# Ordering of Pool padding memsets and upfront casts at the start of the windowed-attention block

A Trainium2 kernel in raw Bass, reviewed for correctness before it was run.

## The reference

~~~python
import jax, jax.numpy as jnp
from jax import lax
import numpy as np
D_MODEL = 1024
BATCH = 1
SEQ = 1024
DEPTH = 2
GRID_W = 64
CTX_LEN = 256
N_MOD = 6
EPS = 1e-6
ROPE_BASE = 10000.0
QBLK = 128
NEG_INF = -1e30
A_HEADS = 12
A_NOPE = 64
A_ROPE = 32
A_QK = A_NOPE + A_ROPE
A_V = 64
A_Q_LORA = 256
A_KV_LORA = 128
A_IN = A_Q_LORA + A_KV_LORA + A_ROPE
B_GROUPS = 4
B_GDIM = 64
B_WIDTH = B_GROUPS * B_GDIM
EVEN_IN = A_IN + B_WIDTH
EVEN_MIX = A_HEADS * A_V + B_WIDTH
C_HEADS = 12
C_KV_HEADS = 4
C_GROUP = C_HEADS // C_KV_HEADS
C_HDIM = 64
C_WINDOW = 128
C_QW = C_HEADS * C_HDIM
C_KW = C_KV_HEADS * C_HDIM
D_GROUPS = 4
D_GDIM = 64
D_WIDTH = D_GROUPS * D_GDIM
D_WINDOWS = (2, 4, 8, 16)
ODD_IN = C_QW + 2 * C_KW + D_WIDTH
ODD_MIX = C_QW + D_WIDTH
D_FF = 2816
CONV_W = 3
N_EVEN = (DEPTH + 1) // 2
N_ODD = DEPTH // 2
kernel_name = 'hybrid_mla_fnet_swa_pool_dit'
def rmsnorm(x, g):
    xf = x.astype(jnp.float32)
    y = xf * lax.rsqrt(jnp.mean(xf * xf, axis=-1, keepdims=True) + EPS)
    return (y * g.astype(jnp.float32)).astype(x.dtype)
def modulate(u, shift, scale):
    return u * (1 + scale) + shift
def axial_rope_tables(rows, rot_dim, dtype):
    n_freq = rot_dim // 4
    inv = ROPE_BASE ** (-jnp.arange(n_freq, dtype=jnp.float32) / n_freq)
    row = jnp.broadcast_to(jnp.arange(rows, dtype=jnp.float32)[:, None], (rows, GRID_W)).reshape(-1)
    col = jnp.broadcast_to(jnp.arange(GRID_W, dtype=jnp.float32)[None, :], (rows, GRID_W)).reshape(-1)
    ang = jnp.concatenate([row[:, None] * inv, col[:, None] * inv], axis=-1)
    return jnp.cos(ang).astype(dtype), jnp.sin(ang).astype(dtype)
def apply_rope(x, cos, sin):
    h = x.shape[-1] // 2
    x1, x2 = x[..., :h], x[..., h:]
    cs, sn = cos[None, :, None, :], sin[None, :, None, :]
    return jnp.concatenate([x1 * cs - x2 * sn, x1 * sn + x2 * cs], axis=-1)
def attend_grouped(q, k, v, scale, sink=None):
    s = jnp.einsum('bqkgd,bskd->bkgqs', q, k).astype(jnp.float32) * scale
    if sink is not None:
        sk = jnp.broadcast_to(sink.astype(jnp.float32)[None, :, :, None, None], s.shape[:-1] + (1,))
        s = jnp.concatenate([s, sk], axis=-1)
    p = jax.nn.softmax(s, axis=-1)[..., :k.shape[1]].astype(v.dtype)
    return jnp.einsum('bkgqs,bskd->bqkgd', p, v)
def latent_dense_attention(q, k, v, k_ctx, v_ctx, scale):
    B, L, H, dq = q.shape
    nb = L // QBLK
    n_ctx = k_ctx.shape[1]
    qb = jnp.moveaxis(q.reshape(B, nb, QBLK, H, dq), 1, 0)
    def block(qi):
        s = jnp.concatenate([jnp.einsum('bqhd,bchd->bhqc', qi, k_ctx),
                             jnp.einsum('bqhd,bkhd->bhqk', qi, k)], axis=-1).astype(jnp.float32) * scale
        p = jax.nn.softmax(s, axis=-1).astype(v.dtype)
        return (jnp.einsum('bhqc,bchd->bqhd', p[..., :n_ctx], v_ctx)
                + jnp.einsum('bhqk,bkhd->bqhd', p[..., n_ctx:], v))
    o = lax.map(block, qb)
    return jnp.moveaxis(o, 0, 1).reshape(B, L, -1)
def window_attention(q, k, v, k_ctx, v_ctx, sink, scale):
    B, L = q.shape[:2]
    nb = L // QBLK
    n_ctx = k_ctx.shape[1]
    span = 3 * QBLK
    pad = ((0, 0), (QBLK, QBLK), (0, 0), (0, 0))
    k_pad, v_pad = jnp.pad(k, pad), jnp.pad(v, pad)
    qb = jnp.moveaxis(q.reshape((B, nb, QBLK) + q.shape[2:]), 1, 0)
    rel = jnp.arange(span)[None, :] - QBLK - jnp.arange(QBLK)[:, None]
    band = jnp.abs(rel) <= C_WINDOW
    sink_col = jnp.broadcast_to(sink.astype(jnp.float32)[None, :, :, None, None], (B, C_KV_HEADS, C_GROUP, QBLK, 1))
    def block(args):
        i, qi = args
        start = i * QBLK
        ki = lax.dynamic_slice_in_dim(k_pad, start, span, axis=1)
        vi = lax.dynamic_slice_in_dim(v_pad, start, span, axis=1)
        key_pos = start - QBLK + jnp.arange(span)
        valid = band & ((key_pos >= 0) & (key_pos < L))[None, :]
        s_ctx = jnp.einsum('bqkgd,bckd->bkgqc', qi, k_ctx).astype(jnp.float32) * scale
        s_win = jnp.einsum('bqkgd,bskd->bkgqs', qi, ki).astype(jnp.float32) * scale
        s_win = jnp.where(valid, s_win, NEG_INF)
        p = jax.nn.softmax(jnp.concatenate([s_ctx, s_win, sink_col], axis=-1), axis=-1).astype(v.dtype)
        return (jnp.einsum('bkgqc,bckd->bqkgd', p[..., :n_ctx], v_ctx)
                + jnp.einsum('bkgqs,bskd->bqkgd', p[..., n_ctx:n_ctx + span], vi))
    o = lax.map(block, (jnp.arange(nb), qb))
    return jnp.moveaxis(o, 0, 1).reshape(B, L, C_QW)
def fourier_mix(u, w_f):
    B, L, _ = u.shape
    z = u.reshape(B, L, B_GROUPS, B_GDIM).astype(jnp.float32)
    z = jnp.fft.fft2(z, axes=(1, 3), norm='ortho').real.astype(u.dtype)
    return jnp.einsum('blgc,gcd->blgd', z, w_f).reshape(B, L, B_WIDTH)
def multiscale_pool(u, w_p, p_scale):
    B, L, _ = u.shape
    z = u.reshape(B, L, D_GROUPS, D_GDIM).astype(jnp.float32)
    cs = jnp.concatenate([jnp.zeros((B, 1, D_GROUPS, D_GDIM), jnp.float32), jnp.cumsum(z, axis=1)], axis=1)
    t = jnp.arange(L)[:, None]
    half = jnp.asarray(D_WINDOWS, jnp.int32)[None, :] // 2
    lo = jnp.clip(t - half, 0, L)
    hi = jnp.clip(t + half, 0, L)
    grp = jnp.arange(D_GROUPS)[None, :]
    win_sum = cs[:, hi, grp, :] - cs[:, lo, grp, :]
    mean = win_sum / (hi - lo).astype(jnp.float32)[None, :, :, None]
    pooled = (mean - z).astype(u.dtype)
    y = jnp.einsum('blgc,gcd->blgd', pooled, w_p).reshape(B, L, D_WIDTH)
    return y * p_scale
def mla_keys_values(h, ckv_g, w_ukv, k_g):
    B, L, _ = h.shape
    ckv = h[..., A_Q_LORA:A_Q_LORA + A_KV_LORA]
    k_rope = h[..., A_Q_LORA + A_KV_LORA:A_IN]
    kv = (rmsnorm(ckv, ckv_g) @ w_ukv).reshape(B, L, A_HEADS, A_NOPE + A_V)
    k = jnp.concatenate([kv[..., :A_NOPE], jnp.broadcast_to(k_rope[:, :, None, :], (B, L, A_HEADS, A_ROPE))], axis=-1)
    return rmsnorm(k, k_g), kv[..., A_NOPE:]
def mla_queries(h, cq_g, w_uq, q_g):
    B, L, _ = h.shape
    q = (rmsnorm(h[..., :A_Q_LORA], cq_g) @ w_uq).reshape(B, L, A_HEADS, A_QK)
    return rmsnorm(q, q_g)
def rope_tail(x, cos, sin):
    return jnp.concatenate([x[..., :A_NOPE], apply_rope(x[..., A_NOPE:], cos, sin)], axis=-1)
def even_mixer(u_ctx, u_lat, w_in, cq_g, ckv_g, w_uq, w_ukv, q_g, k_g, w_f, w_out, cos, sin, ctx_out):
    scale = A_QK ** -0.5
    B, L, _ = u_lat.shape
    h_ctx = u_ctx @ w_in
    h_lat = u_lat @ w_in
    k_ctx, v_ctx = mla_keys_values(h_ctx, ckv_g, w_ukv, k_g)
    k_lat, v_lat = mla_keys_values(h_lat, ckv_g, w_ukv, k_g)
    q_lat = rope_tail(mla_queries(h_lat, cq_g, w_uq, q_g), cos, sin)
    k_lat = rope_tail(k_lat, cos, sin)
    o_lat = latent_dense_attention(q_lat, k_lat, v_lat, k_ctx, v_ctx, scale)
    y_lat = jnp.concatenate([o_lat, fourier_mix(h_lat[..., A_IN:], w_f)], axis=-1) @ w_out
    y_ctx = None
    if ctx_out:
        Bc, C, _ = u_ctx.shape
        q_ctx = mla_queries(h_ctx, cq_g, w_uq, q_g)[:, :, :, None, :]
        o_ctx = attend_grouped(q_ctx, k_ctx, v_ctx, scale).reshape(Bc, C, -1)
        y_ctx = jnp.concatenate([o_ctx, fourier_mix(h_ctx[..., A_IN:], w_f)], axis=-1) @ w_out
    return y_ctx, y_lat
def gqa_keys_values(h, k_g):
    B, L, _ = h.shape
    k = rmsnorm(h[..., C_QW:C_QW + C_KW].reshape(B, L, C_KV_HEADS, C_HDIM), k_g)
    v = h[..., C_QW + C_KW:C_QW + 2 * C_KW].reshape(B, L, C_KV_HEADS, C_HDIM)
    return k, v
def gqa_queries(h, q_g):
    B, L, _ = h.shape
    return rmsnorm(h[..., :C_QW].reshape(B, L, C_HEADS, C_HDIM), q_g)
def odd_mixer(u_ctx, u_lat, w_in, q_g, k_g, sink, w_p, p_scale, w_out, cos, sin, ctx_out):
    scale = C_HDIM ** -0.5
    B, L, _ = u_lat.shape
    h_ctx = u_ctx @ w_in
    h_lat = u_lat @ w_in
    k_ctx, v_ctx = gqa_keys_values(h_ctx, k_g)
    k_lat, v_lat = gqa_keys_values(h_lat, k_g)
    q_lat = apply_rope(gqa_queries(h_lat, q_g), cos, sin).reshape(B, L, C_KV_HEADS, C_GROUP, C_HDIM)
    k_lat = apply_rope(k_lat, cos, sin)
    o_lat = window_attention(q_lat, k_lat, v_lat, k_ctx, v_ctx, sink, scale)
    y_lat = jnp.concatenate([o_lat, multiscale_pool(h_lat[..., C_QW + 2 * C_KW:], w_p, p_scale)], axis=-1) @ w_out
    y_ctx = None
    if ctx_out:
        Bc, C, _ = u_ctx.shape
        q_ctx = gqa_queries(h_ctx, q_g).reshape(Bc, C, C_KV_HEADS, C_GROUP, C_HDIM)
        o_ctx = attend_grouped(q_ctx, k_ctx, v_ctx, scale, sink).reshape(Bc, C, C_QW)
        y_ctx = jnp.concatenate([o_ctx, multiscale_pool(h_ctx[..., C_QW + 2 * C_KW:], w_p, p_scale)], axis=-1) @ w_out
    return y_ctx, y_lat
def conv_ffn(u, w_up, conv_w, conv_b, w_down):
    h = u @ w_up
    hp = jnp.pad(h, ((0, 0), (1, 1), (0, 0)))
    h = hp[:, :-2] * conv_w[0] + hp[:, 1:-1] * conv_w[1] + hp[:, 2:] * conv_w[2] + conv_b
    return (jax.nn.silu(h[..., :D_FF]) * h[..., D_FF:]) @ w_down
def setup_inputs(seed: int = 0) -> dict:
    key = jax.random.key(seed)
    ks = iter(jax.random.split(key, 32))
    D = D_MODEL
    def nrm(shape, scale):
        return jax.random.normal(next(ks), shape, jnp.float32) * scale
    def gain(shape):
        return 1.0 + nrm(shape, 0.02)
    return {
        'x': nrm((BATCH, SEQ, D), 1.0),
        'c': nrm((BATCH, D), 1.0),
        'ctx': nrm((BATCH, CTX_LEN, D), 1.0),
        'c_ctx': nrm((D,), 1.0),
        'mod_w': nrm((DEPTH, D, N_MOD * D), 0.5 * D ** -0.5),
        'mod_b': nrm((DEPTH, N_MOD * D), 0.01),
        'norm1_g': gain((DEPTH, D)),
        'norm2_g': gain((DEPTH, D)),
        'mla_w_in': nrm((N_EVEN, D, EVEN_IN), D ** -0.5),
        'mla_cq_g': gain((N_EVEN, A_Q_LORA)),
        'mla_ckv_g': gain((N_EVEN, A_KV_LORA)),
        'mla_w_uq': nrm((N_EVEN, A_Q_LORA, A_HEADS * A_QK), A_Q_LORA ** -0.5),
        'mla_w_ukv': nrm((N_EVEN, A_KV_LORA, A_HEADS * (A_NOPE + A_V)), A_KV_LORA ** -0.5),
        'mla_q_g': gain((N_EVEN, A_QK)),
        'mla_k_g': gain((N_EVEN, A_QK)),
        'fnet_w': nrm((N_EVEN, B_GROUPS, B_GDIM, B_GDIM), B_GDIM ** -0.5),
        'even_w_out': nrm((N_EVEN, EVEN_MIX, D), EVEN_MIX ** -0.5),
        'win_w_in': nrm((N_ODD, D, ODD_IN), D ** -0.5),
        'win_q_g': gain((N_ODD, C_HDIM)),
        'win_k_g': gain((N_ODD, C_HDIM)),
        'win_sink': nrm((N_ODD, C_KV_HEADS, C_GROUP), 0.5),
        'pool_w': nrm((N_ODD, D_GROUPS, D_GDIM, D_GDIM), D_GDIM ** -0.5),
        'pool_scale': 0.5 + nrm((N_ODD, D_WIDTH), 0.1),
        'odd_w_out': nrm((N_ODD, ODD_MIX, D), ODD_MIX ** -0.5),
        'ffn_up': nrm((DEPTH, D, 2 * D_FF), D ** -0.5),
        'ffn_conv_w': nrm((DEPTH, CONV_W, 2 * D_FF), CONV_W ** -0.5),
        'ffn_conv_b': nrm((DEPTH, 2 * D_FF), 0.01),
        'ffn_down': nrm((DEPTH, D_FF, D), D_FF ** -0.5),
    }
def reference(x, c, ctx, c_ctx, mod_w, mod_b, norm1_g, norm2_g,
              mla_w_in, mla_cq_g, mla_ckv_g, mla_w_uq, mla_w_ukv, mla_q_g, mla_k_g, fnet_w, even_w_out,
              win_w_in, win_q_g, win_k_g, win_sink, pool_w, pool_scale, odd_w_out,
              ffn_up, ffn_conv_w, ffn_conv_b, ffn_down):
    rows = x.shape[1] // GRID_W
    cos_a, sin_a = axial_rope_tables(rows, A_ROPE, x.dtype)
    cos_w, sin_w = axial_rope_tables(rows, C_HDIM, x.dtype)
    h_ctx = ctx
    for i in range(DEPTH):
        ctx_out = i < DEPTH - 1
        j = i // 2
        m_lat = jnp.split((jax.nn.silu(c) @ mod_w[i] + mod_b[i])[:, None, :], N_MOD, axis=-1)
        m_ctx = jnp.split(jax.nn.silu(c_ctx) @ mod_w[i] + mod_b[i], N_MOD, axis=-1)
        u_lat = modulate(rmsnorm(x, norm1_g[i]), m_lat[0], m_lat[1])
        u_ctx = modulate(rmsnorm(h_ctx, norm1_g[i]), m_ctx[0], m_ctx[1])
        if i % 2 == 0:
            y_ctx, y_lat = even_mixer(u_ctx, u_lat, mla_w_in[j], mla_cq_g[j], mla_ckv_g[j], mla_w_uq[j], mla_w_ukv[j],
                                      mla_q_g[j], mla_k_g[j], fnet_w[j], even_w_out[j], cos_a, sin_a, ctx_out)
        else:
            y_ctx, y_lat = odd_mixer(u_ctx, u_lat, win_w_in[j], win_q_g[j], win_k_g[j], win_sink[j],
                                     pool_w[j], pool_scale[j], odd_w_out[j], cos_w, sin_w, ctx_out)
        x = x + m_lat[2] * y_lat
        x = x + m_lat[5] * conv_ffn(modulate(rmsnorm(x, norm2_g[i]), m_lat[3], m_lat[4]),
                                    ffn_up[i], ffn_conv_w[i], ffn_conv_b[i], ffn_down[i])
        if ctx_out:
            h_ctx = h_ctx + m_ctx[2] * y_ctx
            h_ctx = h_ctx + m_ctx[5] * conv_ffn(modulate(rmsnorm(h_ctx, norm2_g[i]), m_ctx[3], m_ctx[4]),
                                                ffn_up[i], ffn_conv_w[i], ffn_conv_b[i], ffn_down[i])
    return x
_drawn_inputs = setup_inputs
def setup_inputs(seed=0):
    import zlib
    import numpy as np
    out = dict(_drawn_inputs(seed))
    spreads = {}
    factors = {'ctx': 3.727,
     'mod_b': 4.363,
     'norm1_g': 8.0,
     'norm2_g': 6.51,
     'mla_cq_g': 8.0,
     'mla_ckv_g': 8.0,
     'mla_q_g': 8.0,
     'mla_k_g': 8.0,
     'win_q_g': 8.0,
     'win_k_g': 8.0,
     'win_sink': 8.0,
     'pool_scale': 4.642,
     'ffn_conv_b': 8.0}
    for name, (base, spread) in spreads.items():
        noise = np.random.default_rng([zlib.crc32(name.encode()), seed]).standard_normal(out[name].shape)
        drawn = base * np.exp(spread * noise) if base else spread * noise
        out[name] = __import__('jax').numpy.asarray(drawn.astype(out[name].dtype))
    for name, factor in factors.items():
        out[name] = (out[name] * factor).astype(out[name].dtype)
    return out
~~~

## The kernel before

This version failed with a data race:

~~~text
RaceCondition: Serialization hazard (Pool instruction with Q7 core 0 writing SBUF partitions 64-79 then Pool instruction with Q7 core 4 writing SBUF partitions 64-79): the earlier instruction is Pool instruction #234 and engine Pool is only synchronized with Pool instructions through #229 when the current instruction issues; two Q7 cores both reading, or both writing, the same 16 SBUF partitions at the same time can corrupt data and hang the Pool engine (seen on trn2 hardware). Make the Pool engine wait for the earlier instruction's completion before it issues the current one.
Earlier instruction:
I-9264 :  PL Memset out=[dt.bfloat16@part87_8972_set+81920:[[1280, 64], [1, 1280]]] mode=Const constant=0  update:S[h1_pad]++1
Current instruction:
I-9266 :  PL TensorCopy wait:S[h1_hi]>=1 out=[dt.bfloat16@part81_8966_set:[[2048, 128], [1, 512]]] in=[dt.float32@h1_stage_h0_8978_set:[[512, 128], [1, 512]]]  update:S[h1_cast]++1
~~~

Parts that the change does not touch are left out, as marked.

~~~python
from contextlib import ExitStack, contextmanager
from itertools import count
import numpy as np
import concourse.bass as bass
from concourse import mybir
F32 = mybir.dt.float32
BF16 = mybir.dt.bfloat16
F32R = mybir.dt.float32r
ALU = mybir.AluOpType
ACT = mybir.ActivationFunctionType
AX_X = mybir.AxisListType.X
ds = bass.ds
P = 128
D = 1024
KT = D // P
SEQ, CTX = 1024, 256
T = SEQ + CTX
GRID_W = 64
DEPTH = 2
N_MOD = 6
EPS = 1e-6
BANK = 512
CH = [(0, 512), (512, 1024), (1024, 1280)]
STREAMS = [(0, SEQ, 0), (SEQ, T, 1)]
A_HEADS, A_NOPE, A_ROPE, A_V = 12, 64, 32, 64
A_QK = A_NOPE + A_ROPE
A_SCALE = A_QK ** -0.5
C_HEADS, C_KV, C_HD = 12, 4, 64
C_GROUP = C_HEADS // C_KV
C_SCALE = C_HD ** -0.5
D_FF = 2816
FT = D_FF // P
MASKED = -1e30
C_IDENT, C_ONES, C_BONES, C_R0, C_R1, C_SEL, C_GE, C_LE, C_COSC, C_SINC = [i * P for i in range(10)]
N_CONST = 10 * P
(W_MODB, W_NG, W_CQG, W_CKVG, W_G0, W_G1, W_SINK, W_PS, W_FN, W_PW) = np.cumsum(
    [0, 192, 4 * KT * 2, 2, 1, 2, 2, 12, 2, 256]).tolist()
N_SMALL = W_PW + 256
# ... lines 39 to 90 left out
def program(nc, a, out):
    ctx = ExitStack()
    with ctx:
        def sb(name, shape, dt=F32):
            return ctx.enter_context(nc.sbuf_tensor(name, shape, dt))
        held = []
        def sem(name):
            held.append(nc.alloc_semaphore(name))
# ... lines 99 to 103 left out
        X = sb("X", [P, KT, T])
# ... lines 105 to 113 left out
        PS = ctx.enter_context(nc.psum_tensor("PS", [P, 8 * BANK], F32))
        BASE = -(-nc.sbuf_base // 32) * 32
        ARENA = (nc.sbuf_usable_end - BASE) // 4
        parts = count()
        O_ACC = ARENA - T
        O_SQ = ARENA - 4 * T
# ... lines 120 to 133 left out
        def input_and_mods(norm, rhs, take):
            GROUPS, GW = DEPTH * N_MOD * D // (4 * BANK), 4 * BANK
            TILES = 6
            LATER = (GROUPS - 1) * KT
# ... lines 138 to 140 left out
            W = [big(at + b * D, KT, P) for b in range(2)]
# ... lines 142 to 144 left out
            R = W0[:2] + [big(O_H + 6 * T - GW, GW), big(at, GW), big(at + GW, GW), big(at + 2 * GW, GW)]
# ... lines 146 to 150 left out
            MB, CB = [6, 3, 6, 6, 6, 6], 7
            slot = [i % 5 if i < 15 else 2 + (i - 15) % 4 for i in range(LATER)]
            turns = {(0, KT): 0, (1, 0): 1, (1, 4): 2, (2, 3): 3, (3, 4): 4, (4, 5): 5}
            AHEAD = {17: 2, 22: 3, 29: 4, 36: 5}
# ... lines 155 to 325 left out
        def split_norm(tag, layer, which, n, uh, ul, lnb, tt1, end=ARENA):
            chunks = [c for c in CH if c[0] < n]
            streams = [x for x in STREAMS if x[0] < n]
            s = {n_: nc.alloc_semaphore(tag + n_) for n_ in ("sq", "sum", "acc", "ln", "rinv", "t", "uh", "ul")}
# ... lines 330 to 386 left out
        class Chunked:
            def __init__(self, tag, layer, which, n, seq, u, sq, acc, tt, banks):
                self.s = {n_: nc.alloc_semaphore(tag + n_) for n_ in ("sq", "sum", "acc", "ln", "rinv", "t", "uh", "ul")}
# ... lines 390 to 476 left out
        def linear_out(tag, layer, w, rhs, n, woff, source, norm, ahead, reload=False):
            rh, rl = rhs
            chunks = norm.chunks
            NC = len(chunks)
            W = [big(woff + b * D, KT, P) for b in range(2)]
            Wh = [place(tag + f"wh{b}", woff + (2 + b) * D, KT, P) for b in range(2)]
            Wl = [place(tag + f"wl{b}", woff + (4 + b) * D, KT, P) for b in range(2)]
            PAIRS = KT // 2
            TILES = len(ahead.raw)
            CUT = KT if NC == 3 else KT // 2
# ... lines 487 to 728 left out
        O_LNB, O_TT = ARENA - 3 * T, ARENA - 2 * T
        FFN_AT = [dict(u=(KT * T, 0, 2 * KT * T), W=(36864, 8192), Wh=(18432, 9216), Wl=(19456, 35840),
# ... lines 731 to 737 left out
        def ffn_ahead(layer):
            at, tag = FFN_AT[layer], f"f{layer}_"
            tiles = [a["w_up"][layer][kind * FT:kind * FT + 1] for kind in range(1 + layer)]
            names = {n_: [nc.alloc_semaphore(tag + n_)] * 2 for n_ in ("hi", "lo")}
            names = {"w": [nc.alloc_semaphore(tag + f"w{b}") for b in range(len(tiles))],
# ... lines 743 to 746 left out
        def ffn(layer, n, norm, ahead, after=None, nxt=None, stored=None):
            tag = f"f{layer}_"
            chunks = norm.chunks
            NC = len(chunks)
            streams = [x for x in STREAMS if x[0] < n]
            NG = FT // 2
            at = FFN_AT[layer]
            with ExitStack() as c2:
                gh = place(tag + "gh", at["gh"], 2, n)
                gl = place(tag + "gl", at["gh"] + 2 * n, 2, n)
                TILES = len(ahead.raw)
# ... lines 758 to 762 left out
                WD = big(at["WD"], 2, D)
# ... lines 764 to 774 left out
                PLACES = [(0, 0), (0, 1), (1, 0), (1, 1)]
                UPB = [0, 3]
                DNB = [6, 7]
                THIRD = [(0, 6), (1, 7), (2, 2)][:NC]
                TB = [6, 7, 0, 1, 2, 4, 5]
                EARLY = 5
# ... lines 781 to 783 left out
                NO = len(by_tile)
                LAST = NG - 1
# ... lines 786 to 837 left out
                def _(pe):
# ... lines 839 to 858 left out
                    def first():
                        def one(c, place, k):
                            norm.ready(pe, c, k)
                            mm = three(u(k, [(c, UPB[place] + c)]), Wh[place][:, k, :], Wl[place][:, k, :],
# ... lines 863 to 868 left out
                        if TILES == 2:
                            for place in range(2):
                                split(0, place)
                            for k in range(KT):
                                for place in range(2):
                                    one(0, place, k)
                                if k == 3:
                                    totals()
                        for c in range(TILES - 1, NC):
                            for place in range(2):
                                if c == 0:
                                    split(0, place)
                                for k in range(KT):
                                    one(c, place, k)
                                    if (c, place, k) == (0, 0, 3):
                                        totals()
# ... lines 885 to 1141 left out
        O_MIX = KT * T
        O_H = O_MIX + KT * T
        O_A = O_H + 6 * T
        u0 = place("u0h", 0, KT, T), place("u0l", O_MIX, KT, T)
        FIRST_END = O_A + 2 * T + 6 * D + 3 * 4 * BANK
        norm00 = split_norm("n0_", 0, 0, T, *u0, big(O_A, T), big(O_A + T, T), FIRST_END)
        U = big(0, KT, T)
        MIX = big(O_MIX, KT, T)
        H = big(O_H, 6, T)
# ... lines 1151 to 1156 left out
        def latents_and_fourier():
            HALF = SEQ // 2
# ... lines 1159 to 1167 left out
            E = take(2, HALF)
            O = take(2, HALF)
            FW = take(2, 2 * P)
            AB = take(6, 2, 2, P)
            AMID = take(2 * P)
            o = O_MIX
            SBS = take(2, HALF)
            DF = take(4, 2 * HALF + 2)
            ALT = take(HALF)
            DC = take(2, 2, CTX)
            assert o <= O_MIX + 6 * T
            COS, SIN, NYQ = slice(0, HALF), slice(HALF, 2 * HALF), slice(2 * HALF, 2 * HALF + 1)
# ... lines 1180 to 1332 left out
        def heads0():
# ... lines 1334 to 1363 left out
            NU = 11
            NA = NU - 1
            NM = 26
            LAST = A_HEADS - 1
            NS = 21
            OB, RB, TB = 3, 4, 6
            MB = [RB, TB, RB + 1]
            NB = [5, 7]
            PB = [RB, TB, RB, TB, RB, RB]
            CO, CS = TB * BANK + CTX, TB * BANK + CTX + P
            with ExitStack() as c2:
                s = {n: sem("h0_" + n) for n in
                     ("tab", "w0", "w1", "one", "zero", "pad", "kr", "krc", "krt", "krm", "krp", "krs", "S", "P", "PV", "raw", "rawc",
                      "sq", "nt", "rt", "ln", "rinv", "t1", "ts", "ta", "out", "hi", "lo", "cast", "vs", "mx", "mc", "mn", "mrow",
                      "mr", "o", "bc", "lnr", "rs", "fin", "ad")}
                block = c2.enter_context(nc.Block())
# ... lines 1380 to 1405 left out
                def _(pool):
                    pool.memset(sk[0:64, :], 0.0).then_inc(s["zero"], 1)
                    pool.wait_ge(s["zero"], 1)
                    for n, x in enumerate((*kh, *kl, *qh, *ql)):
                        pool.memset(x[96:P, :].bitcast(F32), 0.0).then_inc(s["pad"], 1)
                        pool.wait_ge(s["pad"], n + 1)
                    for b in range(2):
                        pool.memset(kh[b][96:97, :].bitcast(F32), 1.0).then_inc(s["one"], 1)
                    pool.wait_ge(s["one"], 2)
                    def values(p):
                        at_least(pool, "PV", NU * (p - 1))
                        pool.tensor_copy(vs[p % 2], V0[:, :, p, :]).then_inc(s["vs"], 1)
                    def cast(p, w):
                        lo, hi = CH[w % 3]
                        src, dst = (kh[p % 2], kb) if w < 3 else (qh[p % 2], qb)
                        if w == 0:
                            at_least(pool, "mx", NM * p)
                        pool.wait_ge(s["hi"], 6 * p + w + 1)
                        pool.tensor_copy(dst[0:A_QK, lo:hi], src[0:A_QK, lo:hi].bitcast(F32)).then_inc(s["cast"], 1)
                    def add(h, u):
                        ac, p = acc[h % 2], pr[u % 3]
                        pool.wait_ge(s["P"], NS * h + min(2 * u + 2, NS))
                        if u == 1:
                            at_least(pool, "bc", h - 1)
                            op = pool.tensor_tensor(ac[:, 0:SEQ], pr[0][:, :], p[:, :], ALU.add)
                        elif u < 10:
                            pool.wait_ge(s["ad"], NA * h + u - 1)
                            op = pool.tensor_tensor(ac[:, 0:SEQ], ac[:, 0:SEQ], p[:, :], ALU.add)
# ... lines 1434 to 1437 left out
                    for w in range(6):
                        cast(0, w)
                    for h in range(A_HEADS):
                        for u in range(1, NU):
                            if h < LAST and u == 2:
                                values(h + 1)
                            if h < LAST:
                                for w in {3: (0,), 4: (1, 2), 5: (3, 4), 6: (5,)}.get(u, ()):
                                    cast(h + 1, w)
                            add(h, u)
                @block.tensor
                def _(pe):
                    def three(out, b, keys, lo, hi):
                        pe.matmul(out, kh[b][:, keys], qh[b][:, lo:hi], start=True, stop=False)
                        pe.matmul(out, kh[b][:, keys], ql[b][:, lo:hi], start=False, stop=False)
                        return pe.matmul(out, kl[b][:, keys], qh[b][:, lo:hi], start=False, stop=True)
                    def qk(h, b, u):
                        for n in range(2):
                            i = 2 * u + n
                            if u < 10:
                                at_least(pe, "P", NS * h + i - 2)
                                if u == 0 and isinstance(h, int) and h == 0:
                                    pe.wait_ge(s["one"], 2)
                                if u == 0:
                                    pe.wait_ge(s["mr"], 2 * h + n + 1)
# ... lines 1463 to 1500 left out
                    def project(p, b, use, w):
                        lo, hi = CH[w % 3]
                        if w == 0:
                            pe.wait_ge(s[f"w{b}"], 16 * use + 16)
                            at_least(pe, "sq", 6 * p)
                        elif w == 1:
                            at_least(pe, "fin", p - 1)
                        elif w == 5:
                            pe.wait_ge(s["sq"], 6 * p + 5)
                            pe.wait_ge(s["t1"], 2 * p + 2)
# ... lines 1511 to 1534 left out
                    def step(kind, n, p, b, use):
# ... lines 1536 to 1540 left out
                        if kind == "max" and n < 8:
                            if n == 0:
                                pe.wait_ge(s["cast"], 6 * p + 4)
                            if n == 4:
                                pe.wait_ge(s["cast"], 6 * p + 5)
                            for c, (lo, hi) in enumerate(CH):
                                if (n, c) == (0, 1):
# ... lines 1548 to 1557 left out
                        if kind == "max" and n == 8:
                            pe.wait_ge(s["cast"], 6 * p + 6)
                            for c in range(2):
                                pe.wait_ge(s["mc"], NM * p + 3 * n + c - 2)
# ... lines 1562 to 1569 left out
                    def head(h, b, use, prep, before):
                        for u in range(NU):
                            if u + 1 < NU:
                                qk(h, b, u + 1)
                            elif prep:
                                qk(h + 1, 1 - b, 0)
                            if u == 0 and before:
                                spread(h - 1, 1 - b)
                            for v in (2 * u, 2 * u + 1):
                                if v % 2:
                                    pv(h, b, u)
                                for one in steps_at(v) if prep else []:
                                    step(*one, h + 1, 1 - b, use)
                    pe.wait_ge(s["tab"], 16)
                    for c, (lo, hi) in enumerate(CH):
# ... lines 1585 to 1591 left out
                    for u in range(NU):
                        for one in steps_of(u):
                            step(*one, 0, 0, 0)
                    qk(0, 0, 0)
                    head(0, 0, 0, True, False)
# ... lines 1597 to 1603 left out
                def _(act):
# ... lines 1605 to 1631 left out
                    def high(p, b, w):
                        lo, hi = CH[w % 3]
                        act.wait_ge(s["out"], 6 * p + w + 1)
                        if isinstance(p, int) and p < 2 and w == 0:
                            act.wait_ge(s["pad"], 8)
                        act.activation((kh if w < 3 else qh)[b][0:96, lo:hi], ps(NB[w % 2], hi - lo, slice(0, 96)), ACT.Copy)\
                            .then_inc(s["hi"], 1)
# ... lines 1639 to 1666 left out
                    def head(h, b, prep, before):
                        for u in range(NU):
                            if u + 1 < NU:
                                exps(h, b, u + 1)
                            elif prep:
                                exps(h + 1, 1 - b, 0)
                            if u == 0 and before:
                                inverse_sum(h - 1)
                            if prep:
                                for one in steps_of(u):
                                    step(*one, h + 1, 1 - b)
                        act.wait_ge(s["PV"], NU * h + NU)
                        at_least(act, "fin", h)
# ... lines 1680 to 1687 left out
                    for u in range(NU):
                        for one in steps_of(u):
                            step(*one, 0, 0)
                    exps(0, 0, 0)
                    head(0, 0, True, False)
# ... lines 1693 to 1698 left out
                def _(dve):
# ... lines 1700 to 1708 left out
                    def unit(p, b, w):
# ... lines 1710 to 1727 left out
                        T_ = ps(TB, n, slice(0, 96))
# ... lines 1729 to 1773 left out
                    T_ = PS[64:96, RB * BANK:RB * BANK + T]
# ... lines 1775 to 1779 left out
                    def steps(p, b):
                        for u in range(NU):
                            for one in steps_of(u):
                                step(*one, p, b)
                    steps(0, 0)
                    steps(1, 1)
# ... lines 1786 to 1802 left out
        O_Z = O_V1 + 10 * C_KV * 64
        PAD = 8
        ZW = SEQ + 2 * PAD
        O_B = O_Z + 2 * ZW
        norm10 = Chunked("n1_", 1, 0, T, [(m, lo, hi) for lo, hi in CH for m in range(KT)], (0, 8192, 16384),
                         (O_QK1, O_QK1 + T), O_ACC, O_B + 6 * D, (3, 7, 6))
        names = {n_: [nc.alloc_semaphore(f"in1_{n_}{b}") for b in range(2)] for n_ in ("w", "high", "low")}
# ... lines 1810 to 1818 left out
        Z = big(O_Z, 2, ZW)
# ... lines 1820 to 1891 left out
        def heads1():
# ... lines 1893 to 1902 left out
            QS = 4
# ... lines 1904 to 1908 left out
            acc = [plain(SEQ) for _ in range(2)]
            qb = [plain(SEQ // 2).bitcast(BF16) for _ in range(C_GROUP)]
            kb = [plain(T // 2).bitcast(BF16) for _ in range(2)]
            mc = plain(C_GROUP * 8)
            mcb = plain(C_GROUP * 4).bitcast(BF16)
            s8 = plain(C_HEADS)
            sq = [QK1[:, 1:4:2, SEQ:T], acc[1][:, 0:BANK].rearrange("p (a b) -> p a b", b=CTX)]
# ... lines 1916 to 1922 left out
            OB, RB, NB, TB = 3, 4, 6, 7
            FREE = {1: (2, 3), 2: (0, 1)}
            WIN = [(max(t - 1, 0), min(t + 2, 8)) for t in range(8)]
            pairs = [[(8, 0, 4), (8, 4, 8)], [(9, 0, 4), (9, 4, 8)]]
            pairs += [[(t, *WIN[t]), (7 - t, *WIN[7 - t])] for t in range(4)]
            NU = len(pairs)
            NA = 9
            JS = [2, 0, 1]
            prods = [(0, 0), (0, 2), (0, 1), (1, 0), (1, 1)]
            NW = len(prods)
            NP_ = NU * C_GROUP
            UPFRONT = -1
            slots = {}
            def at(pair, side, kind, *what):
                slots.setdefault((max(pair, UPFRONT), side if pair >= 0 else 0), []).append((kind, *what))
            def product(pair, G, w):
                at(pair - 1, 1 if pair > 1 else 0, "sq", G, w)
# ... lines 1940 to 1967 left out
            EARLY = [(0, 0), (0, 1), (1, 0), (1, 1), (2, 1), (3, 0), (3, 1), (4, 0)]
            STEADY = [(0, 0), (0, 1), (1, 0), (2, 0), (2, 1), (3, 0), (3, 1), (4, 0)]
# ... lines 1970 to 1988 left out
            with ExitStack() as c2:
                s = {n: sem("h1_" + n) for n in
                     ("tab0", "tab1", "one", "zero", "pad", "s8", "S", "P", "PV", "sq", "nt", "ln", "rinv",
                      "t1", "ts", "ta", "out", "hi", "lo", "moved", "cast", "rounded", "mx", "mc", "mn", "mrow", "mr", "o", "es",
                      "ad", "bc", "lnr", "rs", "fin")}
                block = c2.enter_context(nc.Block())
# ... lines 1995 to 1997 left out
                def head(n):
                    return n // C_GROUP, JS[n % C_GROUP]
                def banks(G, w):
                    return FREE.get(NW * G + w, (NB, TB))
                def max_bank(G, jj, qt):
                    return 2 if (G, jj) == (0, 0) and qt % 2 else RB
                def queries(G, j):
                    return (C_GROUP * G + JS.index(j)) % QS
                def moves(G, w):
                    t_, c = prods[w]
# ... lines 2008 to 2024 left out
                    t_, c = prods[w]
                    lo, hi = CH[c]
                    dsts = [(kb[G % 2], 64)] + [(qb[2], 0)] * (c < 2) if t_ == 0 else [(qb[0], 0), (qb[1], 64)]
                    return [(x[0:64, lo:hi], rounded_in(NW * G + w)[r:r + 64, 0:hi - lo]) for x, r in dsts]
                def rounded(q):
                    return 16 * sum(len(rounding(*divmod(n, NW))) for n in range(q))
                def moved(q):
                    return 16 * sum(len(part) for n in range(q) for part in moves(*divmod(n, NW)))
                def staged(G, w):
                    return stages[w + 1 if G == 0 and w < 3 else 0]
                def square_in(q):
                    return sq[q % 2 if q < 4 else 0]
                def rounded_in(q):
                    return early_b[q] if q < 3 else stage_b
                def before(q):
                    return 0 if q < 4 else q
                def halved(x, m):
                    return x[:, 0:m // CTX, :]
                def in_halves(x):
                    return x.rearrange("p (a b) -> p a b", b=CTX)
                @block.sync
                def _(sp):
                    for c in range(2):
                        for t_ in range(2):
                            sp.dma_start(rope[t_][:, c * BANK:(c + 1) * BANK], a["rope1"][:, t_, c * BANK:(c + 1) * BANK])\
                                .then_inc(s[f"tab{c}"], 16)
                    for G in range(C_KV):
                        for w in range(NW):
                            q = NW * G + w
                            m = CH[prods[w][1]][1] - CH[prods[w][1]][0]
                            at_least(sp, "S", 2 * NU * (C_GROUP * G + (-3 if w < 3 else -1)))
                            first, second = moves(G, w)
                            stage_h, stage_l = staged(G, w)
                            sp.wait_ge(s["hi"], q + 1)
                            for dst, rows_ in first:
                                sp.dma_start(in_halves(dst).bitcast(F32), halved(stage_h[rows_], m).bitcast(F32))\
                                    .then_inc(s["moved"], 16)
                            sp.wait_ge(s["cast"], q + 1)
                            at_least(sp, "mx", 24 * (G - 1) + (8 if w < 3 else 24))
                            for dst, x in rounding(G, w):
                                sp.dma_start(dst, x).then_inc(s["rounded"], 16)
                            sp.wait_ge(s["lo"], q + 1)
                            for dst, rows_ in second:
                                sp.dma_start(in_halves(dst).bitcast(F32), halved(stage_l[rows_], m).bitcast(F32))\
                                    .then_inc(s["moved"], 16)
                            if q > 1:
                                sp.wait_ge(s["rounded"], rounded(q + 1))
                                sp.wait_ge(s["moved"], moved(q + 1))
                @block.gpsimd
                def _(pool):
                    def cast(G, w):
                        m = CH[prods[w][1]][1] - CH[prods[w][1]][0]
                        q = NW * G + w
                        pool.wait_ge(s["hi"], q + 1)
                        at_least(pool, "rounded", rounded(before(q)))
                        pool.tensor_copy(in_halves(rounded_in(q)[:, 0:m]), halved(staged(G, w)[0], m).bitcast(F32)).then_inc(s["cast"], 1)
                    def add(n, u):
                        ac, p = acc[n % 2], pr[u % 3]
                        pool.wait_ge(s["P"], 2 * NU * n + 2 * u + 2)
                        if u == 1:
                            at_least(pool, "bc", n - 1)
                            pool.tensor_tensor(ac.rearrange("p (a b) -> p a b", a=2), pr[0], p, ALU.add)\
                                .then_inc(s["ad"], 1)
                        for c in range(2 if u > 1 else 0):
                            _, q0, q1 = pairs[u][c]
                            pool.wait_ge(s["ad"], NA * n + 2 * u - 3 + c)
                            pool.tensor_tensor(ac[:, q0 * P:q1 * P], ac[:, q0 * P:q1 * P], p[:, c, 0:(q1 - q0) * P],
                                               ALU.add).then_inc(s["ad"], 1)
                    def casts(pair, side):
                        for kind, *what in steps(pair, side):
                            if kind == "ca":
                                cast(*what)
                    def keys(b):
                        pool.memset(kh[b][64:P, :].bitcast(F32), 0.0).then_inc(s["zero"], 1)
                        pool.wait_ge(s["zero"], b + 1)
                        pool.memset(kh[b][64:65, :].bitcast(F32), 1.0).then_inc(s["one"], 1)
                    def queries_pad(n):
                        pool.memset(ql[n][64:P, :].bitcast(F32), 0.0).then_inc(s["one"], 1)
                    for x in (kb[0], qb[2], qb[0], qb[1], kb[1]):
                        pool.memset(x[64:P, :], 0.0).then_inc(s["pad"], 1)
                    ahead_ = {0: (keys, 0), 1: (queries_pad, 0), 2: (queries_pad, 1)}
                    for kind, *what in steps(UPFRONT, 0):
                        if kind == "ca":
                            cast(*what)
                            if what[1] in ahead_:
                                pad, n = ahead_[what[1]]
                                pad(n)
                    queries_pad(2)
                    queries_pad(3)
                    keys(1)
                    pool.wait_ge(s["one"], 2 + QS)
                    pool.wait_ge(s["pad"], 2 + C_GROUP)
                    for n in range(C_HEADS):
                        for u in range(NU):
                            add(n, u)
                            casts(NU * n + u, 1)
                @block.tensor
                def _(pe):
                    done = {"nt": 0, "row": 0, "spread": 0, "max": 0}
                    def qk(n, u):
                        G, j = head(n)
                        for c, (kt, q0, q1) in enumerate(pairs[u]):
                            i = 2 * NU * n + 2 * u + c
                            w = (q1 - q0) * P
                            at_least(pe, "P", i - 2)
                            if u == 0 and c == 0:
                                pe.wait_ge(s["mr"], n + 1)
                                pe.wait_ge(s["moved"], moved(NW * G + (3 if j == 2 else NW)))
                            ends = [(kt - 1 >= q0 and kt < 8, 0, 0), (kt + 1 < q1 and kt < 8, w - P, 1)]
                            last = [e for e in ends if e[0]]
                            q = queries(G, j)
                            pe.matmul(ps(i % 3, w), ks[G % 2][:, kt * P:(kt + 1) * P], qh[q][:, q0 * P:q1 * P],
                                      start=True, stop=False)
                            mm = pe.matmul(ps(i % 3, w), kh[G % 2][:, kt * P:(kt + 1) * P], ql[q][:, q0 * P:q1 * P],
                                           start=False, stop=not last)
                            for e in last:
                                mm = pe.matmul(ps(i % 3, w)[:, e[1]:e[1] + P], identb[:, :], maskb[:, e[2], :],
                                               start=False, stop=(e is last[-1]))
                            mm.then_inc(s["S"], 1)
                    def value(n, u, unit, c, lo, hi, stop):
                        G, _ = head(n)
                        kt, q0, _ = pairs[u][unit]
                        return pe.matmul(ps(OB, BANK, slice(64 * c, 64 * c + 64))[:, (lo - 4 * c) * P:(hi - 4 * c) * P],
                                         V1[:, kt, G, :], pr[u % 3][:, unit, (lo - q0) * P:(hi - q0) * P],
                                         start=(kt == 8), stop=stop)
                    def pv(n, u):
                        pe.wait_ge(s["P"], 2 * NU * n + 2 * u + 2)
                        if u == 0:
                            at_least(pe, "o", n)
                        (_, a0, a1), (_, b0, b1) = pairs[u]
                        value(n, u, 0, 0, a0, min(a1, 4), False)
                        mm = value(n, u, 1, 1, max(b0, 4), b1, False)
                        if a1 > 4:
                            value(n, u, 1, 0, b0, 4, True)
                            mm = value(n, u, 0, 1, 4, a1, True)
                        mm.then_inc(s["PV"], 1)
                    def spread(n):
                        at_least(pe, "out", done["nt"])
                        pe.wait_ge(s["ad"], NA * (n + 1))
                        for c in range(2):
                            pe.matmul(ps(NB, BANK, slice(64 * c, 64 * c + 64)), ones[:, 0:64],
                                      acc[n % 2][:, c * BANK:(c + 1) * BANK], start=True, stop=False)
                        pe.wait_ge(s["es"], n + 1)
                        for c in range(2):
                            mm = pe.matmul(ps(NB, BANK, slice(64 * c, 64 * c + 64)), ones[96:97, 0:64],
                                           ql[n % QS][96:97, c * BANK:(c + 1) * BANK].bitcast(F32), start=False, stop=True)
                        mm.then_inc(s["bc"], 1)
                        done["spread"] += 1
                    def norms(G, w):
                        t_, c = prods[w]
                        lo, hi = CH[c]
                        q = NW * G + w
                        pe.wait_ge(s["sq"], q + 1)
                        at_least(pe, "lo", q if q > 3 else max(q - 2, 0))
                        at_least(pe, "fin", done["spread"])
                        nb, tb = banks(G, w)
                        m = hi - lo
                        mm = pe.matmul(in_halves(ps(nb, m)), bones, halved(square_in(q), m), start=True, stop=True)
                        if c < 2:
                            mm = pe.matmul(ps(tb, m), rot1[:, 1 - t_, :], QK1[:, 2 * G + t_, lo:hi],
                                           start=True, stop=True)
                        mm.then_inc(s["nt"], 1)
                        done["nt"] += 1
                    def maximum(G, jj, qt):
                        pe.wait_ge(s["rounded"], rounded(NW * G + (2 if jj == 0 and qt < 3 else 3 if jj == 0 else 4 if qt < 4 else 5)))
                        if (G, jj, qt) == (0, 0, 0):
                            pe.wait_ge(s["lo"], 2)
                            pe.wait_ge(s["pad"], 2 + C_GROUP)
                        done["max"] += 1
                        at_least(pe, "mc", done["max"] - (2 if (G, jj) == (0, 0) else 1))
# ... lines 2195 to 2208 left out
                    def rows(G, jj):
                        R = C_GROUP * G + jj
# ... lines 2211 to 2218 left out
                    def side(pair, which):
                        for kind, *what in steps(pair, which):
                            if kind == "nt":
                                norms(*what)
                            elif kind == "max":
                                maximum(*what)
                            elif kind == "row":
                                rows(*what)
                    side(UPFRONT, 0)
                    pe.wait_ge(s["one"], 2 + QS)
                    qk(0, 0)
                    for n in range(C_HEADS):
                        for u in range(NU):
                            if u + 1 < NU:
                                qk(n, u + 1)
                            elif n + 1 < C_HEADS:
                                qk(n + 1, 0)
                            if u == 1 and n:
# ... lines 2237 to 2243 left out
                def _(act):
# ... lines 2245 to 2266 left out
                    def high(G, w):
# ... lines 2268 to 2270 left out
                        at_least(act, "moved", moved(before(q)))
                        at_least(act, "cast", before(q))
                        act.activation(halved(staged(G, w)[0], m), in_halves(ps(banks(G, w)[1], m)), ACT.Copy)\
                            .then_inc(s["hi"], 1)
                    def row(G, jj):
                        act.wait_ge(s["mrow"], C_GROUP * G + jj + 1)
                        act.activation(ql[(C_GROUP * G + jj) % QS][64:65, :], PS[64:65, RB * BANK:RB * BANK + SEQ],
                                       ACT.Copy).then_inc(s["mr"], 1)
                    def side(pair, which):
                        for kind, *what in steps(pair, which):
                            if kind == "sq":
                                square(*what)
                            elif kind == "nt":
                                inverse(*what)
                            elif kind == "hi":
                                high(*what)
                            elif kind == "row":
                                row(*what)
                    def attend(n, u):
                        pair = NU * n + u
# ... lines 2291 to 2309 left out
                    def end(n):
                        G, j = head(n)
                        h = C_GROUP * G + j
                        act.wait_ge(s["PV"], NU * (n + 1))
                        at_least(act, "fin", n)
# ... lines 2315 to 2320 left out
                    for n in range(C_HEADS):
                        for u in range(NU):
                            if u + 1 < NU:
                                attend(n, u + 1)
                            elif n + 1 < C_HEADS:
                                attend(n + 1, 0)
                            if u == 1 and n:
# ... lines 2328 to 2333 left out
                def _(dve):
                    def finish(n):
                        G, j = head(n)
                        h = C_GROUP * G + j
                        half = slice(64 * (h % 2), 64 * (h % 2) + 64)
                        dve.wait_ge(s["rs"], n + 1)
# ... lines 2340 to 2357 left out
                    def rotated(G, w):
# ... lines 2359 to 2373 left out
                        T_ = ps(tb, m)
# ... lines 2375 to 2389 left out
                    def maximum(G, jj, qt):
                        m = 8 * jj + qt
                        dve.wait_ge(s["mx"], 24 * G + m + 1)
                        if qt == 0:
                            at_least(dve, "mn", C_GROUP * (G - 1) + jj + 1)
                        lo, hi = WIN[qt]
                        rb = max_bank(G, jj, qt)
                        dve.reduce_max(mc[:, m:m + 1], PS[:, rb * BANK + CTX:(rb + 1) * BANK + (hi - lo) * P], AX_X)\
                            .then_inc(s["mc"], 1)
                    def negated(G, jj):
                        h = C_GROUP * G + JS[jj]
                        dve.wait_ge(s["mc"], 24 * G + 8 * (jj + 1))
                        at_least(dve, "mrow", C_GROUP * (G - 1) + jj + 1)
                        dve.tensor_scalar(mcb[:, 8 * jj:8 * jj + 8], mc[:, 8 * jj:8 * jj + 8], s8[:, h:h + 1], -1.0,
                                          ALU.max, ALU.mult).then_inc(s["mn"], 1)
                    def side(pair, which):
                        for kind, *what in steps(pair, which):
                            if kind == "tn":
                                turn(*what)
                            elif kind == "ro":
                                rotated(*what)
                            elif kind == "lo":
                                low(*what)
                            elif kind == "max":
                                maximum(*what)
                            elif kind == "mn":
                                negated(*what)
                    dve.tensor_scalar(s8, sml[:, W_SINK:W_SINK + C_HEADS], 1 / C_SCALE, None, ALU.mult)\
                        .then_inc(s["s8"], 1)
# ... lines 2419 to 2455 left out
def kernel(**inputs):
# ... lines 2457 to 2485 left out
    put(W_SINK, np.tile(f["win_sink"].reshape(1, -1), (P, 1)))
# ... lines 2487 to 2492 left out
    w = f["mla_w_in"][0]
    pad = np.zeros((D, 96), np.float32)
    z["w_in0"] = tiles(np.concatenate([w[:, :416], pad, w[:, 416:]], 1))
    uq = f["mla_w_uq"][0].reshape(2, P, A_HEADS, A_QK).transpose(2, 1, 0, 3).reshape(A_HEADS, P, -1)
    ukv = f["mla_w_ukv"][0].reshape(P, A_HEADS, 128)
# ... lines 2498 to 2500 left out
    w = f["win_w_in"][0]
    qs = w[:, :768].reshape(D, C_KV, C_GROUP, 64)
    ks = w[:, 768:1024].reshape(D, C_KV, 64)
    z["w_in1"] = np.concatenate([tiles(w[:, 1280:])] + [t for g in range(C_KV) for t in (
# ... lines 2505 to 2515 left out
    for name, v in z.items():
        v = np.ascontiguousarray(v)
        arrays["in_" + name] = v
        args[name] = nc.dram_tensor("in_" + name, v.shape, F32, kind="ExternalInput").ap()
    out = nc.dram_tensor("out", (P, KT, SEQ), F32, kind="ExternalOutput").ap()
# ... lines 2521 to 2525 left out
~~~

## The change

At the start of `heads1` the Pool engine zeroes the upper halves of the bf16 maximum operands, rounds the first products to bf16, and fills the padding rows of the key and query tiles. Memsets starting at partition 64 and copies starting at partition 0 split the partitions differently over the Q7 cores, so they must not overlap. The change makes Pool wait on its own semaphores at each switch between the two shapes: `pad` before the first cast, `cast` after each upfront cast, and `one` after each interleaved padding. The interleaving stays, so the first casts still go ahead of most of the padding.

~~~diff
--- before.py
+++ after.py
@@ -2101,15 +2101,20 @@
                     def queries_pad(n):
                         pool.memset(ql[n][64:P, :].bitcast(F32), 0.0).then_inc(s["one"], 1)
                     for x in (kb[0], qb[2], qb[0], qb[1], kb[1]):
                         pool.memset(x[64:P, :], 0.0).then_inc(s["pad"], 1)
-                    ahead_ = {0: (keys, 0), 1: (queries_pad, 0), 2: (queries_pad, 1)}
+                    pool.wait_ge(s["pad"], 2 + C_GROUP)
                     for kind, *what in steps(UPFRONT, 0):
                         if kind == "ca":
+                            w = what[1]
                             cast(*what)
-                            if what[1] in ahead_:
-                                pad, n = ahead_[what[1]]
-                                pad(n)
+                            pool.wait_ge(s["cast"], w + 1)
+                            if w == 0:
+                                keys(0)
+                            elif w < 3:
+                                queries_pad(w - 1)
+                            if w < 3:
+                                pool.wait_ge(s["one"], w + 1)
                     queries_pad(2)
                     queries_pad(3)
                     keys(1)
                     pool.wait_ge(s["one"], 2 + QS)
~~~

## The check

The check is the build for the chip, then a run in the instruction-level simulator with its race detector on. The run must end, and the outputs must be finite and agree with the reference within bounds. The ways it can end:

A. it passes
B. a data race: two accesses to the same memory (SBUF, PSUM or DRAM) that nothing orders, a PSUM bank conflict among them
C. a semaphore race: a wait that different increments can meet, or an increment or clear that is not ordered with a wait and can change what the wait sees
D. deadlock or hang: instructions wait on each other for ever, whether the build finds the cycle, the simulator stops, or the run times out
E. NaN or inf turns up in an output or on the way
F. wrong values: finite, but they differ from the reference by more than the check allows
G. a read of memory that was never written or still holds another tile's data, or an access out of bounds
H. the build refuses the kernel: no space, an operand or instruction that the hardware rules do not allow, or a check of the builder such as low-precision accumulation
I. the chip stops the program with an error

## The review, before the run

**Q7 core mapping, the reported fault.** The message shows a memset on `x[64:P]` using core 0 for partitions 64-79, while a 128-partition copy uses core 4 there. The Trainium skill's "GPSIMD Engine Reference" says that consecutive Pool instructions are no barrier between cores.

Trace of Pool after the change:
- Five memsets on `[64:P]` share one mapping. Then `pool.wait_ge(s["pad"], 2 + C_GROUP)` asks for 5 and five were issued.
- `cast(0,0)` starts at partition 0. `pool.wait_ge(s["cast"], w + 1)` asks for 1.
- `keys(0)`: memset `[64:P]`, `zero` ≥ 1, memset `[64:65]`, then `one` ≥ 1.
- `cast(0,1)`, `cast` ≥ 2, `queries_pad(0)`, `one` ≥ 2.
- `cast(0,2)`, `cast` ≥ 3, `queries_pad(1)`, `one` ≥ 3.
- Any later upfront cast is itself waited on before `queries_pad(2)`.
- `queries_pad(2)`, `queries_pad(3)` and `keys(1)` start at 64. `zero` ≥ 2 is met inside `keys(1)`.
- `one` totals 1+1+1+1+1+1 = 6, which equals `2 + QS`.
- In the main loop `add` and `cast` both start at partition 0, so the mapping never changes again.

The use of `w` as the count is right while upfront casts belong to G=0 and come in order, as the product numbering suggests.

**Deadlock.** The new waits are met by earlier Pool instructions. `cast` needs only `hi` from ScalarE, and `rounded(before(q))` is 0 for q < 4. In the code shown, nothing upstream of `hi` waits for Pool in the first three products. Safe.

**Padding against other writers.** The rounding DMAs write `x[0:64, lo:hi]`, disjoint from the memsets on `[64:P]`. ScalarE `row(0,0)` writes `ql[0][64:65]`. It waits for `mrow`, which follows the maxima needing `rounded(3)`, hence `cast` ≥ 3. `cast(0,2)` now issues only after `one` ≥ 2, so `queries_pad(0)` is complete. `row(0,1)` follows the fourth cast and thus `one` ≥ 3. PE waits for `one` ≥ 6 before `qk(0, 0)`.

**Early staging in `acc[0]`.** The message's row pitch of 2048 bf16 fits `early_b[0]` lying in `acc[0]`. `add(0,1)` overwrites that buffer after `P` ≥ 4. That follows `mr` ≥ 1, and so the `rounded(3)` wait. Safe.

**Least trusted place: `rounded` in the first group.** PE waits for `rounded(2)` in `maximum(0,0,qt<3)`. The counts are 32 for w=0 and 16 for w=1, so 48; w=2 adds another 32. SP waits only `if q > 1`, after issuing the q=2 DMAs. The separate banks `FREE = {1: (2, 3), 2: (0, 1)}` suggest that product 2 runs beside these maxima.

A count of 48 could then include q=2 completions while a q=0 or q=1 transfer is unfinished. "DMA: Bandwidth & Descriptors" warns of exactly this sharing of one semaphore. The previous run stopped at the first cast, before this wait was exercised. The hidden scheduling lines could order it, or an earlier version could already have run with it. The change does not touch it.

From q=2 on, SP's waits for `rounded(q+1)` and `moved(q+1)` make later counts unambiguous. The first `moved` wait is `moved(3)`, a full total.

**Uninitialised reads and numerics.** Rows 64-127 of `kb` and `qb` are zeroed, and PE waits for `pad` before the first maximum. `kh` and `ql` padding is covered by `one`. The arithmetic is unchanged. No shape, dtype or allocation is altered, so a build refusal is unlikely.

The reported hazard is closed at every switch of mapping. The remaining doubt is older code behind it.

Chances: A 56%, B 13%, C 19%, D 3%, E 1%, F 4%, G 2%, H 1%, I 1%.

Forecast: A

## The result

The version failed with a semaphore race.

~~~text
SemaphoreRace: SP (I-9015) increments semaphore 154:h1_rounded from 48 to 64 and is not ordered after PE (I-9643)'s wait for it >= 48, which can be met by SP (I-8997) (incremented it to 16), SP (I-8998) (incremented it to 32), SP (I-9006) (incremented it to 48) and also by SP (I-8998) (incremented it to 32), SP (I-9006) (incremented it to 48) and this update: on hardware the wait may pass after either.
~~~

## The repair

A later version passed the same check. Against the failing version:

~~~diff
--- before.py
+++ after.py
@@ -2061,20 +2061,21 @@
                                     .then_inc(s["moved"], 16)
                             sp.wait_ge(s["cast"], q + 1)
                             at_least(sp, "mx", 24 * (G - 1) + (8 if w < 3 else 24))
                             for dst, x in rounding(G, w):
                                 sp.dma_start(dst, x).then_inc(s["rounded"], 16)
                             sp.wait_ge(s["lo"], q + 1)
                             for dst, rows_ in second:
                                 sp.dma_start(in_halves(dst).bitcast(F32), halved(stage_l[rows_], m).bitcast(F32))\
                                     .then_inc(s["moved"], 16)
+                            if q > 0:
+                                sp.wait_ge(s["rounded"], rounded(q + 1))
                             if q > 1:
-                                sp.wait_ge(s["rounded"], rounded(q + 1))
                                 sp.wait_ge(s["moved"], moved(q + 1))
                 @block.gpsimd
                 def _(pool):
                     def cast(G, w):
                         m = CH[prods[w][1]][1] - CH[prods[w][1]][0]
                         q = NW * G + w
                         pool.wait_ge(s["hi"], q + 1)
                         at_least(pool, "rounded", rounded(before(q)))
                         pool.tensor_copy(in_halves(rounded_in(q)[:, 0:m]), halved(staged(G, w)[0], m).bitcast(F32)).then_inc(s["cast"], 1)
~~~

## Why

**The lines.** SP issues the rounding DMAs with `sp.dma_start(dst, x).then_inc(s["rounded"], 16)`. All of them count on one semaphore, and SP waits for that count only under `if q > 1:`. On PE, `maximum` waits with `pe.wait_ge(s["rounded"], rounded(NW * G + (2 if jj == 0 and qt < 3 else ...)))`.

**The counts.** With `prods = [(0, 0), (0, 2), (0, 1), (1, 0), (1, 1)]`, `rounding` gives two DMAs for q=0, one for q=1 and two for q=2. The totals are `rounded(1)` = 32, `rounded(2)` = 48 and `rounded(3)` = 80. So the increments to 16 and 32 belong to q=0, the one to 48 to q=1, and the one from 48 to 64 is the first of q=2. These match I-8997, I-8998, I-9006 and I-9015 in the message. Among the wait formulas printed, 48 arises only for G=0, jj=0, qt<3. The message does not say which of those `qt` I-9643 serves.

**The order of events.**
1. SP issues q=0's two DMAs, then q=1's one, and waits for none of them.
2. For q=2, SP waits for `hi` ≥ 3 and `cast` ≥ 3. Its `at_least(sp, "mx", ...)` argument is negative there.
3. `cast(0, 2)` on Pool needs `hi` and `rounded(before(q))`, which is 0 for q < 4. In `high`, the `moved` and `cast` thresholds are 0 too. No visible wait on this path requires 48, or PE's wait, to have passed.
4. SP issues q=2's first DMA. Four increments of 16 may now be in flight, and any three of them make 48.

PE's wait can therefore pass on I-8998, I-9006 and I-9015 with I-8997 outstanding, which is the second set in the message. By the order of `dsts`, I-8997 carries the first 64 rows and 512 columns of `kb[0]`, which is missing data of the kind the wait is meant to guard.

**The repair.** The cure is `if q > 0:` around `sp.wait_ge(s["rounded"], rounded(q + 1))`. After q=1, SP waits for 48 while only three increments have been issued, so that wait can be met in one way. No q=2 increment can start before all three transfers have landed, so PE's 48 also has one meaning. This is a real ordering; it does not merely quiet the checker. It adds no cycle, because the awaited DMAs have already been issued.

The `moved` wait stays under `q > 1`. The smallest `moved` threshold above 0 visible on another engine is `moved(3)`, the full total at that point. No visible wait asks for `rounded(1)`, so q=0 needs none.

**What has nothing to do with it.** The Pool waits added in the reviewed change do not bear on this race. The SP and PE lines behind it are the same in the version before, whose run stopped at the Pool hazard. The repair leaves the Pool code as it was, and that version passed, so the Pool hazard was closed.

**Not settled.** The steps table is left out, so the exact place on PE of q=2's `norms` relative to these maxima rests on the tool's word "not ordered".

## On a chip

It could do harm: the Trainium skill's "DMA: Bandwidth & Descriptors" says that transfers in flight on one semaphore can fill each other's count, and reports stale partitions from this on trn2. Here PE's maximum could read rows of `kb[0]` or `qb[2]` that have not landed. No chip run is shown, and how far a wrong maximum would move the output is not known.

## The review in hindsight

The review found the cause and chose another letter. Under "Least trusted place" it counted 32 + 16 = 48, saw SP wait only `if q > 1`, and said that 48 "could then include q=2 completions while a q=0 or q=1 transfer is unfinished". It then gave C 19% and forecast A.

The step that went wrong is: "The hidden scheduling lines could order it, or an earlier version could already have run with it." Both are possibilities, and neither was backed by a line. The second was weakened by the review's own remark that the previous run stopped before this wait.

The first could be tested further in the visible code. SP's path to the q=2 DMA runs through `hi`, `cast` and `lo`, and `before(q)` sets Pool's and ScalarE's extra thresholds to 0 for q < 4. What was left was an order set in unseen lines, such as PE's placing of `norms(0, 2)` after the maximum.

`FREE = {1: (2, 3), 2: (0, 1)}` spoke against that. Product 2 gets banks 0 and 1, while `max_bank` gives 2 or `RB` = 4 for those maxima, whose reductions read on into banks 3 and 5, an arrangement that lets the two overlap. The review cited this dictionary and still let the unseen lines outweigh it.

"The change does not touch it" was true, but the check judges the whole kernel.

Its trace of the Pool counts was right.

## What to carry to other kernels

Where several DMAs count on one semaphore, take each partial threshold and ask whether the issuer can start the next transfer before that threshold is known to be met. If it can, the wait has more than one way to pass; make the issuer wait for that same total first, or give each transfer in flight its own semaphore. When a change clears the fault that stopped the last run, also check the code that run did not get past.
